# A change to a kernel

A Trainium2 kernel in raw Bass. Each change is traced through the code before it is run; then its result is given, and at the end why.

## The inputs

From the reference program:

~~~python
D_MODEL = 1024
BATCH = 1
SEQ = 512
DEPTH = 2
CHUNK = 64
Q_BLOCK = 128
ROPE_THETA = 10000.0
EPS = 1e-6
NEG_INF = -1e30
A_HEADS = 8
A_KV_HEADS = 2
A_HEAD_DIM = 64
A_WINDOW = 128
A_WIN_CHUNKS = A_WINDOW // CHUNK
MLA_HEADS = 8
MLA_Q_RANK = 256
MLA_KV_RANK = 128
MLA_NOPE = 64
MLA_ROPE = 32
MLA_V = 64
FOX_HEADS = 8
FOX_HEAD_DIM = 64
N_BRANCH = 3
BRANCH_WIDTH = 512
P_HEADS = 8
P_NKEYS = 128
P_EXPERTS = P_NKEYS * P_NKEYS
P_DKEY = 128
P_HALF = P_DKEY // 2
P_TOPK = 16
P_TOKEN_BLOCK = 128
IN_SIZES = (A_HEADS * A_HEAD_DIM, A_KV_HEADS * A_HEAD_DIM, A_KV_HEADS * A_HEAD_DIM,
            MLA_Q_RANK, MLA_KV_RANK, MLA_ROPE,
            FOX_HEADS * FOX_HEAD_DIM, FOX_HEADS * FOX_HEAD_DIM, FOX_HEADS * FOX_HEAD_DIM, FOX_HEADS,
            N_BRANCH * D_MODEL)
IN_COLS = sum(IN_SIZES)
kernel_name = "hybrid_chunk_causal_swa_mla_fox_peer"
~~~

The reference program's inputs, by name, type and shape:

~~~text
x: float32 [1, 512, 1024]
c: float32 [1, 1024]
w_ada: float32 [2, 1024, 6144]
b_ada: float32 [2, 6144]
norm1_g: float32 [2, 1024]
norm2_g: float32 [2, 1024]
w_in: float32 [2, 1024, 5800]
b_gate: float32 [2, 3072]
b_forget: float32 [2, 8]
swa_sink: float32 [2, 8]
swa_qnorm: float32 [2, 64]
swa_knorm: float32 [2, 64]
mla_q_norm: float32 [2, 256]
mla_w_q_up: float32 [2, 256, 768]
mla_kv_norm: float32 [2, 128]
mla_w_kv_up: float32 [2, 128, 1024]
mla_qnorm: float32 [2, 96]
mla_knorm: float32 [2, 96]
fox_qnorm: float32 [2, 64]
fox_knorm: float32 [2, 64]
w_branch: float32 [2, 3, 512, 1024]
w_out: float32 [2, 1024, 1024]
peer_w_q: float32 [2, 1024, 1024]
peer_sub_keys: float32 [2, 2, 128, 64]
peer_u: float32 [2, 16384, 1024]
peer_v: float32 [2, 16384, 1024]
~~~

## The kernel

This version passes the check below. Parts that the changes do not touch are left out, as marked.

~~~python
from contextlib import ExitStack
import numpy as np
import concourse.bass as bass
from concourse import mybir
F32 = mybir.dt.float32
F32R = mybir.dt.float32r
BF16 = mybir.dt.bfloat16
U32 = mybir.dt.uint32
ALU = mybir.AluOpType
ACT = mybir.ActivationFunctionType
AX = mybir.AxisListType
ds = bass.ds
# ... lines 13 to 31 left out
def ring(first, n):
    return [(first + i) % SLOTS for i in range(n)]
COLUMNS = {"query": 6, "select": 12, "route": 24, "rest": 8}
QUERY_TILES = 2
DOWN = 8
TILES = {
# ... lines 38 to 48 left out
    "rest": (1, [0, 1, 2, 3] * 2),
    "down": (KEYS // DOWN, [0, 1, 2, 3] * 2),
}
STAGES = ["ada", "norm1", "swa_kv", "swa", "mla_c", "mla", "fox", "gates", "w_out",
          "norm2", "query", "select", "route", "rest", "down",
          "picked", "early", "routed", "late", "summed"]
PHASES = ["ada", "norm1", "swa_kv", "swa", "mla_c", "mla", "fox", "gates", "w_out", "norm2", "experts"]
STEPS = {"ada": 2, "norm1": 1, "swa_kv": 1, "swa": PAIRS, "mla_c": 1, "mla": PAIRS, "fox": PAIRS,
         "gates": 4, "w_out": 2, "norm2": 1, "query": 4, "select": TT, "route": 2,
         "rest": 1, "down": KEYS // DOWN,
# ... lines 59 to 61 left out
for _name, _w in COLUMNS.items():
# ... lines 63 to 65 left out
EXPERT_STAGES = tuple(COLUMNS) + ("down",)
# ... lines 67 to 85 left out
    def __init__(self, sem, per_step, credit=8):
        self.sem = sem
# ... lines 88 to 94 left out
    def at(self, stage, layer, step, n):
        return layer * self.per_layer + step * self.per_step.get(stage, 0) + (self.base[stage] + n)
class Chain:
    def __init__(self, eng, own):
        self.eng, self.own = eng, own
    def begin(self, stage, layer, step, start=0):
# ... lines 101 to 109 left out
    def settle_for_search(self):
        self.settle()
        self.eng.sem_inc(self.held, 1)
# ... lines 113 to 121 left out
def build_trunk(nc, x_t, stream, vecs, consts, c_t, tab_u, tab_v, u_rows, v_rows, out_t, route_dram, act_dram, layers=LAYERS):
    stages = PHASES
    ctx = ExitStack()
    with ctx:
# ... lines 126 to 130 left out
        def signal(name, per_step, credit=8):
            signals.append(Signal(sem(name), per_step, credit))
            return signals[-1]
# ... lines 134 to 148 left out
        at = [0]
# ... lines 150 to 159 left out
        oT = [carve(4 * T, [4, T]) for _ in range(3)]
# ... lines 161 to 188 left out
        at[0] = shared
# ... lines 190 to 192 left out
        rest = carve(8 * 128, [8, 128])
# ... lines 194 to 202 left out
        at[0] = shared
        route = [carve(128 * TOKENS, [128, TOKENS]) for _ in range(2)]
# ... lines 205 to 226 left out
        u_parts = [sb("u_hi", [128, 4, 1024], F32R), sb("u_lo", [128, 4, 1024], F32R)]
# ... lines 228 to 252 left out
        tile_loaded = [signal(f"tile_loaded{s}", {n: 16 * k.count(s) for n, (_, k) in TILES.items()}, credit=0)
                       for s in range(SLOTS)]
        tile_used = signal("tile_used", {n: len(k) for n, (_, k) in TILES.items() if n not in EXPERT_STAGES}, credit=8)
        boundary = sem("boundary")
        held = sem("held")
# ... lines 258 to 260 left out
        stream_rstd = signal("stream_rstd", {"norm1": 1, "norm2": 1})
        stream_scaled = signal("stream_scaled", {"norm1": KT, "norm2": KT})
        tiles_n = {"swa_kv": 2, "swa": 1, "mla_c": 5, "mla": 5, "fox": 3}
        norms_n = {"swa_kv": 1, "swa": 1, "mla_c": 2, "mla": 4, "fox": 2}
        proj_ready = signal("proj_ready", {"mla_c": 1, "mla": 4, "swa": 1})
        proj_squared = signal("proj_squared", {"swa_kv": 1, "swa": 1, "mla_c": 3, "mla": 4, "fox": 2})
        proj_sums = signal("proj_sums", norms_n)
        sums_read = signal("sums_read", norms_n)
        proj_rstd = signal("proj_rstd", norms_n)
        proj_drained = signal("proj_drained", tiles_n)
        rotated = signal("rotated", {"swa_kv": 1, "swa": 1, "mla": 4})
        rotation_read = signal("rotation_read", {"swa_kv": 1, "swa": 1, "mla": 4})
        qk_ready = signal("qk_ready", {"swa": 1, "mla": 4, "swa_kv": 1})
        operands_installed = signal("operands_installed", {"swa": 1, "mla": 1, "fox": 1})
        values_installed = signal("values_installed", {"mla": 1, "fox": 1})
        U8 = {"swa": 8, "mla": 8, "fox": 8}
        scores_ready = signal("scores_ready", U8)
        max_ready = signal("max_ready", U8)
        probs_ready = signal("probs_ready", U8)
        probs_scaled = signal("probs_scaled", U8)
        probs_turned = signal("probs_turned", U8)
        turned_copied = signal("turned_copied", U8)
        unit_out = signal("unit_out", U8)
        pair_stored = signal("pair_stored", {"swa": 1, "mla": 1, "fox": 1})
        branch_ready = signal("branch_ready", {"gates": 3})
        bias_copied = signal("bias_copied", {"gates": 1})
        gate_h_hi_done = sem("gate_h_hi_done")
        gate_h_lo_done = sem("gate_h_lo_done")
        gate_hi_done = signal("gate_hi_done", {"gates": 6})
        gate_lo_done = signal("gate_lo_done", {"gates": 6})
        gate_open = signal("gate_open", {"gates": 6})
        branch_gated = signal("branch_gated", {"gates": 6})
        mixed = signal("mixed", {"w_out": 4})
        per_column = {n: len(TILES[n][1]) for n in COLUMNS}
        per_tile = {n: len(TILES[n][1]) for n in EXPERT_STAGES}
        col_hi = signal("col_hi", per_tile)
        col_lo = signal("col_lo", per_tile)
        col_done = signal("col_done", per_tile)
        col_read = signal("col_read", per_column)
        act_stored = [Signal(sem(f"act_stored{b}"), {n: 8 * w for n, w in COLUMNS.items()}, credit=16) for b in range(2)]
        key_scores = signal("key_scores", {"query": 2})
        key_scores_read = signal("key_scores_read", {"query": 2})
        pick_shifted = signal("pick_shifted", {"select": 1})
        pick_exp = signal("pick_exp", {"select": 1})
        picks_ready = signal("picks_ready", {"select": 3})
        picks_turned = signal("picks_turned", {"picked": 1})
        picks_copied = signal("picks_copied", {"picked": 1})
        Q = DENSE // 2 // 4
        QUADS = {}
        first = 0
        for n in range(COLUMNS["route"]):
            width = 0 if n >= 22 else 3 if n % 5 == 4 else 2
            QUADS[n] = list(range(first, first + width))
            first += width
        assert first == Q, first
        iota_placed = sem("iota_placed")
        onehots_i = signal("onehots_i", {"route": Q})
        onehots_g = signal("onehots_g", {"route": Q})
        route_product = signal("route_product", {"route": Q})
        route_copied = signal("route_copied", {"route": Q})
        route_stored = [Signal(sem(f"route_stored{b}"), {"route": 48}, credit=16) for b in range(2)]
        h_hi_done = sem("h_hi_done")
        h_lo_done = sem("h_lo_done")
        act_loaded = [signal(f"act_loaded{b}", {"down": 16}, credit=0) for b in range(2)]
        g_loaded = [signal(f"g_loaded{b}", {"down": 16}, credit=0) for b in range(2)]
        weighted = signal("weighted", {"down": DOWN})
        a_hi_done = signal("a_hi_done", {"down": DOWN})
        a_lo_done = signal("a_lo_done", {"down": DOWN})
        h_turned = sem("h_turned")
        rows_ready = sem("rows_ready")
        sparse_uses = {"early": 8, "routed": Q, "late": 8, "summed": 8}
        row_gathered = [signal(f"row_gathered{b}", {n: 16 * w // GATHERS for n, w in sparse_uses.items()}, credit=0)
                        for b in range(GATHERS)]
# ... lines 334 to 344 left out
        GATE_TILES = [0, 1, 3, 4, 6, 7]
        def enter(eng, stage, layer):
            eng.wait_ge(boundary, (layer * nstage + stages.index(stage)) * 4 + 1)
            eng.sem_inc(held, 1)
        def leave(eng):
            eng.drain().then_inc(boundary, 1)
        def tile(stage, layer, step, n):
            slots = TILES[stage][1]
            slot, turn = slots[n], slots[:n + 1].count(slots[n])
            loaded = tile_loaded[slot]
            return W[:, slot, :], loaded.sem, loaded.at(stage, layer, step, 16 * turn)
# ... lines 356 to 391 left out
        def column(stage, step, n):
            return step * COLUMNS[stage] + (FIRST_COLUMN[stage] + n - (QUERY_TILES if stage == "query" else 0))
        def gather_slot(k):
            return W[:, 4 + k % GATHERS, :] if k % GATHERS < 2 else gathered_rows[:, k % GATHERS - 2, :]
        def gather_place(k):
            for stage, first, steps, width in (("early", 0, 3, 8), ("routed", 24, 2, Q), ("late", 24 + 2 * Q, 1, 8),
                                               ("summed", SPARSE, 16, 8)):
                if k < first + steps * width:
                    return stage, (k - first) // width, (k - first) % width
# ... lines 401 to 405 left out
        def _(sp):
            sp.dma_start(C[:], consts).then_inc(consts_loaded, 16)
            sp.dma_start(xT[:], x_t).then_inc(x_loaded, 16)
            for b in range(2):
                sp.dma_start(spare[:, b, :], consts[:, 0:16]).then_inc(act_stored[b].sem, 16)
                sp.dma_start(spare[:, 2 + b, :], consts[:, 0:16]).then_inc(route_stored[b].sem, 16)
            with sp.Fori(0, layers) as layer:
                sp.dma_start(V[:], vecs[layer]).then_inc(vecs_loaded, 16)
                sp.dma_start(c_rows, c_t).then_inc(vecs_loaded, 16)
                tenant = {}
                count = 0
                for stage in [s for s in STAGES if s in TILES and s not in EXPERT_STAGES]:
                    steps, slots = TILES[stage]
                    before = [tenant[s] for s in slots if s in tenant]
                    if before:
                        sp.wait_ge(tile_used.sem, layer * tile_used.per_layer + (max(before) + 1))
                        sp.sem_inc(held, 1)
                    with sp.Fori(0, steps) as step:
                        for n, slot in enumerate(slots):
                            same = [i - len(slots) for i in range(len(slots)) if slots[i] == slot] + \
                                   [i for i in range(n) if slots[i] == slot]
                            if steps > 1 or same[-1] >= 0:
                                sp.wait_ge(tile_used.sem, tile_used.at(stage, layer, step, same[-1] + 1))
                            src = stream[layer * STREAM_TILES + step * len(slots) + (count + n)]
                            sp.dma_start(W[:, slot, :], src).then_inc(tile_loaded[slot].sem, 16)
                            tenant[slot] = tile_used.base[stage] + (steps - 1) * len(slots) + n
                    count += steps * len(slots)
                sp.wait_ge(tile_used.sem, layer * tile_used.per_layer + (max(tenant.values()) + 1))
                sp.sem_inc(held, 1)
                for stage in COLUMNS:
                    steps, slots = TILES[stage]
                    with sp.Fori(0, steps) as step:
                        for n, slot in enumerate(slots):
                            sp.wait_ge(col_lo.sem, col_lo.at(stage, layer, step, n + 1 - 4))
                            if is_query(stage, n):
                                src = stream[layer * STREAM_TILES + step * QUERY_TILES + (count + n)]
                            else:
                                src = tab_u[layer * KEYS + column(stage, step, n)]
                            sp.dma_start(W[:, slot, :], src).then_inc(tile_loaded[slot].sem, 16)
                def load_down(step):
                    for n, slot in enumerate(TILES["down"][1]):
                        h = n // 4
                        if n % 4 == 0:
                            sp.wait_ge(a_lo_done.sem, a_lo_done.at("down", layer, step, n + 4 - DOWN))
                            sp.dma_start(act_in[:, h].rearrange("p n t -> p (n t)"),
                                         act_dram[:, ds(step * (DOWN * DENSE) + n * DENSE, 4 * DENSE)]
                                         ).then_inc(act_loaded[h].sem, 16)
                            sp.dma_start(g_cur[:, h], route_dram[:, :, ds(step * (DOWN * TOKENS) + n * TOKENS, 4 * TOKENS)]
                                         ).then_inc(g_loaded[h].sem, 16)
                        sp.wait_ge(col_lo.sem, col_lo.at("down", layer, step, n + 1 - 4))
                        sp.dma_start(W[:, slot, :], tab_v[layer * KEYS + step * DOWN + n]).then_inc(tile_loaded[slot].sem, 16)
                for b in range(2):
                    sp.wait_ge(route_stored[b].sem, route_stored[b].at("route", layer, STEPS["route"] - 1, 48))
                    sp.wait_ge(act_stored[b].sem, act_stored[b].at("rest", layer, 0, 0))
                    sp.sem_inc(held, 1)
                load_down(0)
                with sp.Fori(1, 15) as step:
                    load_down(step)
                for b in range(2):
                    sp.wait_ge(act_stored[b].sem, act_stored[b].at("rest", layer, 0, 64))
                    sp.sem_inc(held, 1)
                load_down(15)
                sp.wait_ge(boundary, (layer + 1) * (nstage * 4) + 1)
                sp.sem_inc(held, 1)
            sp.dma_start(out_t, xT[:]).then_inc(out_stored, 16)
            sp.wait_ge(out_stored, 16)
        @block.tensor
        def _(pe):
            mm = nc.tensor.matmul
            def product3(out, w, a, first, last):
                mm(out, w[0], a[0], start=first, stop=False)
                mm(out, w[0], a[1], start=False, stop=False)
                return mm(out, w[1], a[0], start=False, stop=last)
            def load_wait(stage, layer, step, n):
                w, loaded, value = tile(stage, layer, step, n)
                pe.wait_ge(loaded, value)
                return w
            def project(out, w, act, width=128, off=0, pitch=128, kts=KT):
                for k in range(kts):
                    last = mm(out, w[:, k * pitch + off:k * pitch + off + width], act[:, k, :],
                              start=(k == 0), stop=(k == kts - 1))
                return last
            def release(stage, layer, step, m):
                pe.wait_ge(mod_summed.sem, mod_summed.at(stage, layer, step, m + 1))
                pe.sem_inc(tile_used.sem, 1)
            def stream_norm(stage, layer):
                enter(pe, stage, layer)
                for k in range(KT):
                    pe.wait_ge(squares.sem, squares.at(stage, layer, 0, k + 1))
                    mm(NS[:], cst("ones"), sq[:, k % 2, :], start=(k == 0), stop=(k == KT - 1)
                       ).then_inc(square_sums.sem, 1)
                leave(pe)
# ... lines 498 to 502 left out
            def norm_sums(stage, layer, step, u):
                tiles_, parts, _, _, _, ones, rot = norms(stage)[u]
                first = sum(len(x[0]) for x in norms(stage)[:u])
                for i, n in enumerate(tiles_):
                    pe.wait_ge(proj_squared.sem, proj_squared.at(stage, layer, step, first + i + 1))
                    if i == 0:
                        pe.wait_ge(sums_read.sem, sums_read.at(stage, layer, step, u))
                    last = mm(NS[0:parts, :], ones[0:parts, 0:parts], sq[0:parts, (first + i) % 2, :],
                              start=(i == 0), stop=(i == len(tiles_) - 1))
                last.then_inc(proj_sums.sem, 1)
            def norm_rotate(stage, layer, step, u):
                tiles_, parts, _, _, _, _, rot = norms(stage)[u]
# ... lines 515 to 627 left out
            def pairs(stage, layer):
                enter(pe, stage, layer)
                for _, part in prepare(stage, layer, 0, ("swa_kv", layer, 0, 2)):
# ... lines 631 to 637 left out
            with pe.Fori(0, layers) as layer:
# ... lines 639 to 673 left out
                if "gates" in stages:
                    enter(pe, "gates", layer)
                    pe.wait_ge(gate_h_lo_done, (layer + 1) * KT)
                    pe.sem_inc(held, 1)
# ... lines 678 to 702 left out
                if "experts" in stages:
                    enter(pe, "experts", layer)
                    def product(stage, step, n, first=False, quad=None):
                        pe.wait_ge(col_lo.sem, col_lo.at(stage, layer, step, n + 1))
# ... lines 707 to 711 left out
                        for k in range(KT):
                            if first:
                                pe.wait_ge(h_lo_done, layer * KT + (k + 1))
                                pe.sem_inc(held, 1)
                            last = product3(PS[6 + n % 2][:, 0:width],
                                            [u[:, u_buffer(stage, n), k * 128:(k + 1) * 128] for u in u_parts],
# ... lines 718 to 737 left out
                    def query(step, first=False):
                        for n in range(8):
                            product("query", step, n, first=first and n == 0)
                            if n in (2, 3):
                                score_keys(step, n - 2)
                    query(0, first=True)
                    with pe.Fori(1, STEPS["query"]) as step:
                        query(step)
                    def select(step, former=None):
                        for n in range(12):
                            product("select", step, n)
                            if n == 2 and former is not None:
                                turn_picks(former)
                    def turn_h():
                        pe.wait_ge(key_scores_read.sem, key_scores_read.at("query", layer, STEPS["query"] - 1, 2))
                        pe.sem_inc(held, 1)
                        for k in range(KT):
                            for p in range(2):
                                last = mm(pair[:, k * 128:(k + 1) * 128], h_parts[p][:, k, 0:SPARSE], ident_r[:],
                                          start=(p == 0), stop=(p == 1))
                        last.then_inc(h_turned, 1)
                    for n in range(12):
                        product("select", 0, n)
                        if n == 5:
                            turn_h()
                    select(1)
                    with pe.Fori(2, TT) as step:
                        select(step, step - 1)
                    def quad(step, q):
                        pe.wait_ge(onehots_i.sem, onehots_i.at("route", layer, step, q + 1))
                        pe.wait_ge(onehots_g.sem, onehots_g.at("route", layer, step, q + 1))
                        pe.wait_ge(route_copied.sem, route_copied.at("route", layer, step, q - 2))
                        for t in range(4):
                            last = mm(PS[q % 3][:, t * 128:(t + 1) * 128], oh_i[:, q % 4, t, :], oh_g[:, q % 4, t, :],
                                      start=True, stop=True)
                        last.then_inc(route_product.sem, 1)
                    turn_picks(TT - 1)
                    with pe.Fori(0, STEPS["route"]) as step:
                        for n in range(COLUMNS["route"]):
                            product("route", step, n, quad=quad)
                    for n in range(COLUMNS["rest"]):
                        product("rest", 0, n)
                    def outputs(step, first=False, last_step=False):
                        for j in range(DOWN):
                            pe.wait_ge(col_lo.sem, col_lo.at("down", layer, step, j + 1))
                            pe.wait_ge(a_lo_done.sem, a_lo_done.at("down", layer, step, j + 1))
                            opens, ends = first and j == 0, last_step and j == DOWN - 1
                            for i, bank in enumerate(DENSE_BANKS):
                                t0, d0 = i // 2 * 128, i % 2 * 512
                                if opens and i == 0:
                                    pe.wait_ge(route_copied.sem, route_copied.at("route", layer, STEPS["route"] - 1, Q))
                                    pe.sem_inc(held, 1)
                                if opens and i == 4:
                                    pe.wait_ge(col_read.sem, col_read.at("rest", layer, 0, 8))
                                    pe.sem_inc(held, 1)
                                last = product3(PS[bank][:], [a[:, j % 4, t0:t0 + 128] for a in a_parts],
                                                [v[:, j % 4, d0:d0 + 512] for v in u_parts], opens, ends)
                                if ends and i < 5:
                                    last.then_inc(y_ready, 1)
                            last.then_inc(col_done.sem, 1)
                    outputs(0, first=True)
                    with pe.Fori(1, STEPS["down"] - 1) as step:
                        outputs(step)
                    outputs(STEPS["down"] - 1, last_step=True)
                    pe.wait_ge(sparse_copied, layer + 1)
                    pe.sem_inc(held, 1)
                    for k in range(KT):
                        last = nc.tensor.transpose(pair[:, k * 128:(k + 1) * 128],
                                                   gathered_rows[:, 0, k * 128:(k + 1) * 128], cst("ident"))
                    last.then_inc(sparse_turned, 1)
                    for i, bank in enumerate(DENSE_BANKS):
                        pe.wait_ge(y_copied, layer * 6 + (i + 1))
                        pe.sem_inc(held, 1)
                        for c in range(4):
                            d0 = i % 2 * 512 + c * 128
                            last = nc.tensor.transpose(PS[bank][:, c * 128:(c + 1) * 128],
                                                       gathered_rows[:, 1 + i // 2, d0:d0 + 128], cst("ident"))
                        last.then_inc(y_turned, 1)
                    leave(pe)
        @block.scalar
        def _(act):
# ... lines 819 to 839 left out
            def squares_of(stage, layer, step, u):
                tiles_, parts, _, _, _, _, _ = norms(stage)[u]
                first = sum(len(x[0]) for x in norms(stage)[:u])
                for i, n in enumerate(tiles_):
                    square(stage, layer, step, n, parts, first + i)
            def log_mean(stage, layer, step, u):
                tiles_, parts, width, _, _, _, rot = norms(stage)[u]
# ... lines 847 to 863 left out
            def attention(stage, layer, step, beside=()):
# ... lines 865 to 880 left out
                for u in range(len(units) + 2):
# ... lines 882 to 885 left out
                    for _, part, n in [b for b in beside if b[0] == u]:
                        part(stage, layer, step + 1, n)
            def pairs(stage, layer):
                chain.begin(stage, layer, 0)
                for _, part, n in prepare(stage):
# ... lines 891 to 903 left out
            with act.Fori(0, layers) as layer:
# ... lines 905 to 911 left out
                for stage in ("swa_kv", "swa", "mla_c", "mla", "fox"):
# ... lines 913 to 917 left out
                    else:
# ... lines 919 to 923 left out
                        if stage == "mla_c":
# ... lines 925 to 927 left out
                            act.sem_inc(held, 1)
                        chain.end()
                    leave(act)
                if "gates" in stages:
# ... lines 932 to 934 left out
                    def lead_gate(step, g):
                        raw, loaded, value = tile("gates", layer, step, GATE_TILES[g])
# ... lines 937 to 939 left out
                        fn(gate_w[0][:, g % 2, :], raw, ACT.Copy).then_inc(gate_hi_done.sem, 1)
# ... lines 941 to 961 left out
                if "experts" in stages:
# ... lines 963 to 965 left out
                    def lead(stage, step, n):
                        raw, loaded, value = tile(stage, layer, step, n)
                        act.wait_ge(loaded, value)
                        act.wait_ge(col_done.sem, col_done.at(stage, layer, step, n - 3))
                        fn(u_parts[0][:, u_buffer(stage, n), :], raw, ACT.Copy).then_inc(col_hi.sem, 1)
# ... lines 971 to 986 left out
                    def columns(stage, step, first=False, former=None):
                        count = len(TILES[stage][1])
                        for n in range(count):
# ... lines 990 to 992 left out
                            elif stage == "query" and n < 2:
                                if not first:
# ... lines 995 to 999 left out
                    columns("query", 0, first=True)
# ... lines 1001 to 1021 left out
                    with act.Fori(0, STEPS["route"]) as step:
                        for n in range(COLUMNS["route"]):
# ... lines 1024 to 1027 left out
                    for n in range(COLUMNS["rest"]):
                        lead("rest", 0, n)
                        if n == 4:
                            act.wait_ge(row_used.sem, row_used.at("late", layer, 0, 8))
                            act.sem_inc(held, 1)
                            fn(dots, dots, ACT.Gelu).then_inc(sparse_gelu, 1)
                        read_column("rest", 0, n - 2)
                    def lead_down(step, j):
                        raw, loaded, value = tile("down", layer, step, j)
                        act.wait_ge(loaded, value)
                        act.wait_ge(col_done.sem, col_done.at("down", layer, step, j - 3))
                        fn(u_parts[0][:, j % 4, :], raw, ACT.Copy).then_inc(col_hi.sem, 1)
                    def round_weighted(step, j):
                        act.wait_ge(weighted.sem, weighted.at("down", layer, step, j + 1))
                        act.wait_ge(col_done.sem, col_done.at("down", layer, step, j - 3))
                        fn(a_parts[0][:, j % 4, :], act_in[:, j // 4, j % 4, :], ACT.Copy).then_inc(a_hi_done.sem, 1)
                    for n in range(2):
                        lead_down(0, n)
                        read_column("rest", 0, 6 + n)
                    for b in range(2):
                        act.wait_ge(route_stored[b].sem, route_stored[b].at("route", layer, STEPS["route"] - 1, 48))
                        act.sem_inc(held, 1)
                    def splits(step, last=False):
                        for j in range(DOWN):
                            if j + 2 < DOWN:
                                lead_down(step, j + 2)
                            elif not last:
                                lead_down(step + 1, j + 2 - DOWN)
                            round_weighted(step, j)
                    with act.Fori(0, STEPS["down"] - 1) as step:
                        splits(step)
                    splits(STEPS["down"] - 1, last=True)
                    act.wait_ge(row_used.sem, row_used.at("summed", layer, STEPS["summed"] - 1, 8))
                    act.sem_inc(held, 1)
                    for i, bank in enumerate(DENSE_BANKS):
                        if i < 5:
                            act.wait_ge(y_ready, layer * 5 + (i + 1))
                        else:
                            act.wait_ge(col_done.sem, col_done.at("down", layer, STEPS["down"] - 1, DOWN))
                        act.sem_inc(held, 1)
                        fn(gathered_rows[:, 1 + i // 2, i % 2 * 512:i % 2 * 512 + 512], PS[bank][:], ACT.Copy
                           ).then_inc(y_copied, 1)
                    for b in range(2):
                        act.wait_ge(act_stored[b].sem, act_stored[b].at("rest", layer, 0, 64))
                        act.sem_inc(held, 1)
                    leave(act)
        @block.gpsimd
        def _(pool):
# ... lines 1076 to 1079 left out
            with pool.Fori(0, layers) as layer:
                for stage in stages:
                    enter(pool, stage, layer)
                    if stage == "gates":
                        with pool.Fori(0, 4) as step:
                            for g in range(6):
                                pool.wait_ge(gate_hi_done.sem, gate_hi_done.at("gates", layer, step, g + 1))
                                raw, _, _ = tile("gates", layer, step, GATE_TILES[g])
                                nc.gpsimd.tensor_tensor(gate_w[1][:, g % 2, :], raw, gate_w[0][:, g % 2, :].bitcast(F32),
                                                        ALU.subtract).then_inc(gate_lo_done.sem, 1)
                    if stage == "experts":
                        def lower(part, step, n):
                            pool.wait_ge(col_hi.sem, col_hi.at(part, layer, step, n + 1))
                            raw, _, _ = tile(part, layer, step, n)
                            b = u_buffer(part, n)
                            nc.gpsimd.tensor_tensor(u_parts[1][:, b, :], raw, u_parts[0][:, b, :].bitcast(F32),
                                                    ALU.subtract).then_inc(col_lo.sem, 1)
                        def gather(k):
                            where, at_step, i = gather_place(k)
                            pool.wait_ge(row_used.sem, row_used.at(where, layer, at_step, i + 1 - GATHERS))
                            pool.sem_inc(held, 1)
                            nc.gpsimd.indirect_dma_start(
                                gather_slot(k), None, u_rows if k < SPARSE else v_rows,
                                bass.IndirectOffsetOnAxis(ap=row[:, k % SPARSE:k % SPARSE + 1], axis=0)
                            ).then_inc(row_gathered[k % GATHERS].sem, 16)
                        with pool.Fori(0, STEPS["query"]) as step:
                            for n in range(8):
                                lower("query", step, n)
                        for n in range(12):
                            lower("select", 0, n)
                        pool.wait_ge(rows_ready, (layer + 1) * 2)
                        pool.sem_inc(held, 1)
                        for step in range(1, TT):
                            for n in range(12):
                                lower("select", step, n)
                                if n < 8:
                                    gather(8 * (step - 1) + n)
                        upcoming = 24
                        for c in range(2 * COLUMNS["route"] + COLUMNS["rest"]):
                            if c < 2 * COLUMNS["route"]:
                                lower("route", c // COLUMNS["route"], c % COLUMNS["route"])
                            else:
                                lower("rest", 0, c - 2 * COLUMNS["route"])
                            for _ in range(4 if c == 0 else 2):
                                if upcoming < SPARSE + 6:
                                    gather(upcoming)
# ... lines 1126 to 1132 stand in the diff
                    leave(pool)
        @block.vector
        def _(dve):
            chain = Chain(dve, vector_chain)
            chain.held = held
            stt, tt, ts = nc.vector.scalar_tensor_tensor, nc.vector.tensor_tensor, nc.vector.tensor_scalar
            def modulation(stage, layer, step, n, m):
                w, loaded, value = tile(stage, layer, step, n)
                dve.wait_ge(loaded, value)
                dve.wait_ge(mod_summed.sem, mod_summed.at(stage, layer, step, m))
                stt(mod_product, w, 1.0, c_silu, ALU.mult, ALU.mult, accum_out=mod_sum[:, m:m + 1]
                    ).then_inc(mod_summed.sem, 1)
            def add_bias(stage, layer, step, first):
                dve.wait_ge(mod_summed.sem, mod_summed.at(stage, layer, step, KT))
                chunk = ds((step + first) * KT, KT)
                chain.link(tt(modT[:, chunk], mod_sum, V[:, chunk], ALU.add))
            def stream_norm(stage, layer):
                enter(dve, stage, layer)
                chain.begin(stage, layer, 0)
                n1 = stage == "norm1"
                g = gain[:, 0:KT] if n1 else gain[:, KT:2 * KT]
                sc = modT[:, KT:2 * KT] if n1 else modT[:, 4 * KT:5 * KT]
                chain.link(stt(g, sc, 1.0, vec("norm1" if n1 else "norm2"), ALU.add, ALU.mult))
                dve.wait_ge(stream_rstd.sem, stream_rstd.at(stage, layer, 0, 1))
                for k in range(KT):
                    stt(hT[:, k, :], xT[:, k, :], g[:, k:k + 1], rstd[:, 0, :], ALU.mult, ALU.mult
                        ).then_inc(stream_scaled.sem, 1)
                chain.end()
                leave(dve)
            def gain_and_rms(stage, layer, step, u):
                tiles_, parts, _, gains, dests, _, rot = norms(stage)[u]
                dve.wait_ge(proj_rstd.sem, proj_rstd.at(stage, layer, step, u + 1))
                for n, g, dst in zip(tiles_, gains, dests):
# ... lines 1166 to 1168 left out
            def rotation(stage, layer, step, u):
                tiles_, parts, _, _, dests, _, rot = norms(stage)[u]
# ... lines 1171 to 1173 left out
                chain.mark(tt(rope[0:parts, 0, :], qn[0:parts, u % 2, :], cst("cos_" + rot)[0:parts, :], ALU.mult))
                dve.wait_ge(rotated.sem, rotated.at(stage, layer, step, u + 1))
                tt(rope[0:parts, 1, :], P0[n % 2][0:parts, :], cst("sin_" + rot)[0:parts, :], ALU.mult
# ... lines 1177 to 1179 left out
                tt(dests[0][0:parts, :], rope[0:parts, 0, :], rope[0:parts, 1, :], ALU.add
# ... lines 1181 to 1216 left out
            def attention(stage, layer, step, o, beside=()):
# ... lines 1218 to 1229 left out
                def scale(u):
# ... lines 1231 to 1234 left out
                    if stage == "swa":
                        chain.link(tt(total, total, stat[:, 16 + u:17 + u], ALU.add))
# ... lines 1237 to 1240 left out
                for u in range(len(units) + 1):
                    if u < len(units):
                        maxi(u)
                        for _, part, n in [b for b in beside if b[0] == u]:
# ... lines 1245 to 1249 left out
                if beside:
                    install(stage, layer, step + 1)
                    for _, part, n in [b for b in beside if b[0] == len(units)]:
# ... lines 1253 to 1260 left out
            def pairs(stage, layer, o):
                links = PREPARE_LINKS[stage]
                chain.begin(stage, layer, 0)
                for _, part, n in prepare(stage):
# ... lines 1265 to 1278 left out
            with dve.Fori(0, layers) as layer:
                if "ada" in stages:
                    enter(dve, "ada", layer)
                    dve.wait_ge(cond_sigmoid, layer + 1)
                    tt(c_silu, c_rows, c_silu, ALU.mult).then_inc(cond_ready, 1)
                    dve.wait_ge(cond_ready, layer + 1)
                    dve.sem_inc(held, 1)
# ... lines 1286 to 1294 left out
                for stage in ("swa_kv", "swa", "mla_c", "mla", "fox"):
# ... lines 1296 to 1300 left out
                    else:
# ... lines 1302 to 1308 left out
                        if stage == "mla_c":
# ... lines 1310 to 1317 left out
                            chain.link(stt(fgt[0:8, 3, :], fgt[0:8, 0, :], 0.0, fgt[0:8, 2, :], ALU.min, ALU.subtract))
# ... lines 1319 to 1325 left out
                if "gates" in stages:
                    enter(dve, "gates", layer)
                    for k in range(KT):
                        dve.wait_ge(gate_h_hi_done, layer * KT + (k + 1))
                        tt(gate_h[1][:, k, :], hT[:, k, :], gate_h[0][:, k, :].bitcast(F32), ALU.subtract
                           ).then_inc(gate_h_lo_done, 1)
                    with dve.Fori(0, 4) as step:
# ... lines 1333 to 1335 left out
                        for g in range(6):
# ... lines 1337 to 1342 left out
                            tt(gated[:, g % 2, :], sig[:, g % 2, :], PS[2 + g % 2][:], ALU.mult).then_inc(branch_gated.sem, 1)
                            dve.wait_ge(branch_gated.sem, branch_gated.at("gates", layer, step, g + 1))
                            y = mixT[:, ds(2 * step + e, 1), :].rearrange("p a t -> p (a t)")
                            if i == 1:
                                chain.link(tt(gated[:, g % 2, :], gated[:, g % 2, :], gated[:, (g - 1) % 2, :], ALU.add))
                            if i == 2:
                                chain.link(tt(y, gated[:, g % 2, :], gated[:, (g - 1) % 2, :], ALU.add))
# ... lines 1350 to 1362 left out
                if "experts" in stages:
                    enter(dve, "experts", layer)
                    for k in range(KT):
                        dve.wait_ge(h_hi_done, layer * KT + (k + 1))
                        tt(h_parts[1][:, k, :], hT[:, k, :], h_parts[0][:, k, :].bitcast(F32), ALU.subtract
                           ).then_inc(h_lo_done, 1)
                    with dve.Fori(0, 4) as step:
                        chain.begin("query", layer, step)
                        for e in range(2):
# ... lines 1372 to 1375 left out
                            dve.sem_inc(held, 1)
                            for t, c in cells:
                                s, v, _ = cell(t, c)
                                chain.mark(nc.vector.max(v[:, 0:8], s))
                            chain.settle_for_search()
                            for n, (t, c) in enumerate(cells):
                                s, v, x = cell(t, c)
                                chain.mark(nc.vector.match_replace(rest[:, n, :], v[:, 0:8], s, LOWEST))
                                chain.mark(nc.vector.max_index(x[:, 0:8], v[:, 0:8], s))
                            chain.settle_for_search()
                            for n, (t, c) in enumerate(cells):
                                s, v, x = cell(t, c)
                                chain.mark(nc.vector.max(v[:, 8:16], rest[:, n, :]))
                            chain.settle_for_search()
                            for n, (t, c) in enumerate(cells):
                                s, v, x = cell(t, c)
                                chain.mark(nc.vector.max_index(x[:, 8:16], v[:, 8:16], rest[:, n, :]))
# ... lines 1393 to 1417 left out
                    def select(step, former=None, sparse=()):
# ... lines 1419 to 1421 left out
                        chain.link(tt(cand.rearrange("p h (a b) -> p h a b", a=16),
                                      sv[:, :, 0, :].unsqueeze(3).broadcast_to([128, HEADS, 16, 16]),
                                      sv[:, :, 1, :].unsqueeze(2).broadcast_to([128, HEADS, 16, 16]), ALU.add))
                        dve.sem_inc(held, 1)
# ... lines 1426 to 1440 left out
                        tt(top, top, esum[:, 1, :].unsqueeze(2).broadcast_to([128, HEADS, 16]), ALU.subtract
# ... lines 1442 to 1447 left out
                        for half in range(2):
                            chain.link(tt(onehot16, pos_f[:, half, :].unsqueeze(2).broadcast_to([128, 128, 16]),
                                          cst("iota")[:, 0:16].unsqueeze(1).broadcast_to([128, 128, 16]), ALU.is_equal))
                            o4 = onehot16.rearrange("p (h k) c -> p h k c", h=HEADS)
                            chain.link(tt(o4, o4, si[:, :, half, :].unsqueeze(2).broadcast_to([128, HEADS, 16, 16]),
# ... lines 1453 to 1459 left out
                        elif step == 0:
                            stt(row_f, pick[:, 0, :], float(KEYS), pick[:, 1, :], ALU.mult, ALU.add).then_inc(rows_ready, 1)
                            dve.wait_ge(rows_ready, layer * 2 + 1)
                            dve.sem_inc(held, 1)
# ... lines 1464 to 1469 left out
                        tt(pick[:, 2, :].rearrange("p (h k) -> p h k", h=HEADS), top,
# ... lines 1471 to 1474 left out
                    dve.sem_inc(held, 1)
                    nc.vector.tensor_copy(share, pick[:, 2, :]).then_inc(sparse_weights, 1)
                    dve.wait_ge(h_turned, layer + 1)
                    dve.sem_inc(held, 1)
# ... lines 1479 to 1481 left out
                    dve.sem_inc(held, 1)
                    for step in range(2):
                        for q in range(Q):
                            if step == 0 and q == 2:
                                copy_picks(TT - 1)
                                dve.wait_ge(picks_copied.sem, picks_copied.at("picked", layer, 2, 1))
                                dve.sem_inc(held, 1)
                            elif step == 0 and q == 0:
                                dve.wait_ge(picks_copied.sem, picks_copied.at("picked", layer, 1, 1))
                                dve.sem_inc(held, 1)
# ... lines 1492 to 1494 left out
                            tt(oh_i[:, q % 4], pickT[:, 0, four:four + 4].unsqueeze(2).broadcast_to([128, 4, 128]),
                               iota.unsqueeze(1).broadcast_to([128, 4, 128]), ALU.is_equal).then_inc(onehots_i.sem, 1)
                            for t in range(4):
                                last = ts(oh_g[:, q % 4, t, :], iota, pickT[:, 1, four + t:four + t + 1],
                                          pickT[:, 2, four + t:four + t + 1], ALU.is_equal, ALU.mult)
                            last.then_inc(onehots_g.sem, 1)
                            sparse_up(24 + Q * step + q)
                    for k in range(24 + 2 * Q, SPARSE):
                        sparse_up(k)
                    dve.wait_ge(row_used.sem, row_used.at("late", layer, 0, 8))
                    dve.sem_inc(held, 1)
                    nc.vector.memset(pair[:], 0.0).then_inc(sparse_weights, 1)
                    dve.wait_ge(sparse_gelu, layer + 1)
                    dve.sem_inc(held, 1)
                    tt(weight, dots, share, ALU.mult).then_inc(sparse_weights, 1)
                    dve.wait_ge(sparse_weights, (layer + 1) * 3)
                    dve.sem_inc(held, 1)
                    def sparse_down(step, j):
                        landed = row_gathered[j % GATHERS]
                        dve.wait_ge(landed.sem, landed.at("summed", layer, step, 16))
                        dve.wait_ge(row_used.sem, row_used.at("summed", layer, step, j))
                        stt(pair[:], gather_slot(j), weight[:, ds(step * 8 + j, 1)], pair[:], ALU.mult, ALU.add
                            ).then_inc(row_used.sem, 1)
                    def weigh(step, j):
                        h = j // 4
                        if j % 4 == 0:
                            dve.wait_ge(act_loaded[h].sem, act_loaded[h].at("down", layer, step, 16))
                            dve.wait_ge(g_loaded[h].sem, g_loaded[h].at("down", layer, step, 16))
                        a3 = act_in[:, h, j % 4, :].rearrange("p (g t) -> p g t", t=TOKENS)
                        tt(a3, a3, g_cur[:, h, :, (j % 4) * TOKENS:(j % 4 + 1) * TOKENS], ALU.mult).then_inc(weighted.sem, 1)
                    def split(step, last_step=False):
                        for j in range(DOWN):
                            a = act_in[:, j // 4, j % 4, :]
                            if j + 1 < DOWN:
# ... lines 1529 to 1534 stand in the diff
                               ).then_inc(a_lo_done.sem, 1)
                    weigh(0, 0)
                    with dve.Fori(0, STEPS["down"] - 1) as step:
                        split(step)
                    split(STEPS["down"] - 1, last_step=True)
                    dve.wait_ge(row_used.sem, row_used.at("summed", layer, STEPS["summed"] - 1, 8))
                    dve.sem_inc(held, 1)
                    nc.vector.tensor_copy(gathered_rows[:, 0, :], pair[:]).then_inc(sparse_copied, 1)
                    def add_output(k, t0, y):
                        x = xT[:, k, t0:t0 + 128]
                        stt(x, y, modT[:, 5 * KT + k:5 * KT + k + 1], x, ALU.mult, ALU.add)
                    dve.wait_ge(sparse_turned, layer + 1)
                    dve.sem_inc(held, 1)
                    for k in range(KT):
                        add_output(k, 0, pair[:, k * 128:(k + 1) * 128])
                    for i, bank in enumerate(DENSE_BANKS):
                        dve.wait_ge(y_turned, layer * 6 + (i + 1))
                        dve.sem_inc(held, 1)
                        for c in range(4):
                            add_output(i % 2 * 4 + c, SPARSE + i // 2 * 128, PS[bank][:, c * 128:(c + 1) * 128])
                    leave(dve)
    assert not MISCOUNTED, MISCOUNTED
def lay_constants():
    c = np.zeros((128, CONST_COLS), np.float32)
    def put(name, a):
        a = np.asarray(a, np.float32)
        c[:a.shape[0], CONST[name][0]:CONST[name][0] + a.shape[1]] = a
    put("ident", np.eye(128))
    b = np.zeros((128, 128))
    b[:64, :64] = b[64:, 64:] = 1
    put("block64", b)
    put("ones", np.ones((128, 128)))
# ... lines 1567 to 1696 left out
def build(nc, arrays, **options):
# ... lines 1698 to 1700 left out
    route = nc.dram_tensor("route_scratch", (128, DENSE // TOKENS, 128 * TOKENS), F32, kind="Internal").ap()
# ... lines 1702 to 1704 left out
~~~

## The check

Each version is built for the chip and then run in the instruction-level simulator with its race detector on. The run must end, and the outputs must be finite and agree with the reference within bounds. A version can fail by a data race, a semaphore race, a deadlock, NaN or inf, wrong values, a read of memory that it has not written, or a refusal by the build. The simulator fills memory that was never written with NaN and refuses most reads of bytes that still belong to an earlier tile. The race detector takes semaphore waits and drains, with what follows from them, as order. Queue order serves between TensorE's matmuls and transposes, except in the row-tile case below; on another engine it does not order a compute instruction's write after an earlier compute instruction's read, whatever the distance. It also counts as data races, when nothing orders them, two engines on one PSUM bank and 32-partition quadrant, reads included; two matmuls from different row tiles of one tiling mode into one bank and quadrant; and two Pool instructions in which different Q7 cores both read or both write the same 16 partitions, the cores being counted from each operand's start partition. A wait on an engine's compute instruction covers its earlier compute instructions. Most reads of SBUF or PSUM bytes last written under another tensor's name are refused, padding included.

## Change 1, to the kernel above

~~~diff
--- before.py
+++ after.py
@@ -1126,7 +1126,8 @@
                                     upcoming += 1
                         assert upcoming == SPARSE + 6
                         for j in range(KEYS):
-                            lower("down", j // DOWN, j % DOWN)
+                            pool.wait_ge(col_lo.sem, col_lo.at("down", layer, j // DOWN, j % DOWN))
+                            pool.sem_inc(held, 1)
                             if upcoming < 2 * SPARSE:
                                 gather(upcoming)
                                 upcoming += 1
@@ -1529,6 +1530,10 @@
                                 weigh(step, j + 1)
                             elif not last_step:
                                 weigh(step + 1, 0)
+                            dve.wait_ge(col_hi.sem, col_hi.at("down", layer, step, j + 1))
+                            raw, _, _ = tile("down", layer, step, j)
+                            tt(u_parts[1][:, j % 4, :], raw, u_parts[0][:, j % 4, :].bitcast(F32), ALU.subtract
+                               ).then_inc(col_lo.sem, 1)
                             sparse_down(step, j)
                             dve.wait_ge(a_hi_done.sem, a_hi_done.at("down", layer, step, j + 1))
                             tt(a_parts[1][:, j % 4, :], a, a_parts[0][:, j % 4, :].bitcast(F32), ALU.subtract
~~~

### Trace

1. The diff, hunk by hunk.
   - Pool, `down` loop over 128 `j`: `lower("down", ...)` goes; a wait on `col_lo` at `down` index `j % DOWN` and an increment of `held` come in. `gather(upcoming)` stays.
   - DVE, `split`: between `weigh` and `sparse_down` come a wait on `col_hi` at `j + 1`, then a subtract `W[:, slot, :]` minus `u_parts[0][:, j % 4, :]` into `u_parts[1][:, j % 4, :]`, incrementing `col_lo`.

2. Is the new operand set legal? The three operands are SBUF tiles of 128 partitions by 1024, starting at partition 0. The DVE already does the same kind of subtract with a bitcast input and an `a_parts[1]` output. VectorE may read and write SBUF, so nothing is refused here.

3. Are the bytes written before the DVE reads them? `lead_down` waits for `tile_loaded`, then writes `u_parts[0]` and increments `col_hi`. The DVE's wait for `j + 1` covers both the DMA and the rounding. The removed Pool call waited on the same `col_hi` value.

4. Can the DVE overwrite `u_parts[1]` while the PE still reads it? For `j = 0` the former user of buffer 0 is rest column 4. `lead_down(0, 0)` waits `col_done` at -3, which is rest column 4 done (5 of 8). For `j = 5` it waits for down column 1. `col_hi` carries that order to the DVE. Reuse of W is held by the SP wait `col_lo.at("down", ..., n + 1 - 4)`, which now covers the DVE read.

5. Does the new cross-engine path form a cycle? DVE trip 0 needs `col_hi` 1, which ACT gives before any `round_weighted`. Trip 3 calls `weigh(step, 4)`, whose load the SP issues after tile 3, with `col_lo` at down 0. Trip 7 calls `weigh(step + 1, 0)`, where the SP needs `col_lo` 4 (tile 7) and `a_lo_done` 4 of this step, both already given.
   Middle trip 60: ACT's lead of column 60 needs column 56 done, which needs `a_lo_done` for it, from DVE trip 56.
   On Pool, trip `j` waits for `j` down columns lowered and issues gather 134 + j. `assert upcoming == SPARSE + 6` with `SPARSE` 128 fixes that start, and `sparse_down` of trip `j` needs gather 128 + j, issued at Pool trip `j - 6`. That trip waits for only `j - 6` lowerings. The last trip, 127, ends the same way, so no cycle appears.

6. Who now increments `col_lo`? Pool does for query, select, route and rest; the DVE does for down. Let B be the value at the start of rest. Pool gives B+1 to B+8 and the DVE B+9 onward, provided the DVE's first increment comes after Pool's eighth. What orders that?

7. The main waits of the DVE before its first subtract.
   - `row_gathered` for gathers up to 127: Pool issues 4 at `c = 0` and 2 per later column, so the count reaches 128 at `c = 50`, after rest column 2.
   - `row_used` late 8 is the DVE's own. `sparse_gelu` comes from ACT at rest `n == 4`.
   - `act_loaded` and `g_loaded` for `h = 0`: the SP issues them before its first down-tile wait; the route waits ahead of them ask nothing of rest columns.
   - `col_hi` down 1: ACT has led all eight rest columns and called `read_column("rest", 0, 5)`, which by its place follows column 5's product at best. That brings rest lowers 0 to 5. The SP's tile 0 wait asks only B+5.
   None of these covers Pool's `lower("rest", 0, 6)` or `lower("rest", 0, 7)`. ACT's later `read_column("rest", 0, 6)` and `7` come after `lead_down(0, 0)` has already incremented `col_hi`.

8. What can follow? Suppose Pool has completed seven rest lowers, `col_lo` = B+7, and is still inside the eighth. The DVE may complete down column 0's subtract and bring `col_lo` to B+8. The PE's `product("rest", 0, 7)` waits exactly for B+8 and would read `u_parts[1]` buffer 3 before Pool has written it. Before the change one in-order engine made all these increments.

9. Does Pool's new wait close it? At `j = 0` it asks B+8, but it holds only Pool's gathers, not the DVE. It could itself be met by the DVE's increment. At the layer's end `leave` and `enter` on `boundary` order the DVE's last down increments before Pool's next query ones, so that hand-over closes.

10. Weighing: legality, buffer reuse, the gathers and liveness hold. The hand-over of `col_lo` from Pool to DVE between rest and down has no ordering wait. Its first form is a wait, B+8 at the PE, that increments of two engines can meet; a stale read of `u_parts[1]` is the consequence behind it. The likely report is a semaphore race. Timing could hide the bad read, but the missing order is present on every schedule.

Verdict before the run: it fails with a semaphore race (chance of passing: 14 in 100).

### Result

The version failed with a semaphore race.

~~~text
SemaphoreRace: DVE (I-16936) increments semaphore 150:col_lo from 144 to 145 and is not ordered after SP (I-17436)'s wait for it >= 143, which can be met by Pool (I-12044) (incremented it to 143) and also by this update: on hardware the wait may pass after either.
~~~

## Trying a fix

Steps 6 to 8 found it. With B+8 = 144, Pool's increment to 143 is its seventh rest lowering, SP's wait for 143 guards down tile 2, and DVE's 144 to 145 is down column 0. DVE needs to wait for Pool's eighth rest increment first.

~~~diff
--- before.py
+++ after.py
@@ -1539,4 +1539,6 @@
                             tt(a_parts[1][:, j % 4, :], a, a_parts[0][:, j % 4, :].bitcast(F32), ALU.subtract
                                ).then_inc(a_lo_done.sem, 1)
+                    dve.wait_ge(col_lo.sem, col_lo.at("rest", layer, 0, 8))
+                    dve.sem_inc(held, 1)
                     weigh(0, 0)
                     with dve.Fori(0, STEPS["down"] - 1) as step:
~~~

The wait for 144 puts every down increment of the DVE after all eight rest increments of Pool, hence after those that the SP and PE waits count. Pool's rest lowerings need only sparse work that the DVE has already finished, and no down product, so no cycle appears. The boundary orders the hand-over back. The remaining risk is a fault hidden behind the first, since the trace found buffers, gathers and later waits sound. Chance of passing: 88 in 100.

The patched version passed the check.

The run confirms that the added wait clears the race; the patched version was not run on a chip. It cures the fault. "Pool's rest lowerings need only sparse work" is too narrow: `lower` waits on `col_hi`, which also needs tile loads and earlier products. Standing before `weigh(0, 0)`, the wait also holds the first weighings behind Pool's last rest lowerings; the order is needed only before the first subtract.

## Why change 1 failed

The rule is the checker's: an increment that a wait did not count is safe when it is ordered after that wait, or after the increments that the wait counted. The message names an increment of the DVE and a wait of the SP for which neither holds. Before the change Pool made all the increments, and its own order supplied the second case for the waits of both the SP and the PE.

On a chip (not run) the SP could then load down tile 2 into slot 2 while Pool still reads rest column 6 there. The Trainium skill's overview says engines run in parallel and synchronize only through semaphores, so harm is possible, depending on timing.

The trace in hindsight. The forecast before the first run was right, and steps 6 and 7 decided it. Step 10 is false in "Its first form is a wait, B+8 at the PE": the message names the SP's wait for B+7 = 143. Step 4's "Reuse of W is held by the SP wait" and step 10's "buffer reuse" among the things that hold are also false at the hand-over, where the DVE's increment could meet that SP wait while Pool still reads slot 2. Step 8's PE wait at 144 was open to the same fault, though the run did not report it. In the patched version the DVE's increments come after those that this wait and Pool's own wait at 144 count, which also settles step 9's doubt. The other recounted numbers hold. Step 7's use of `read_column` rested on left-out lines, hedged by "at best".

To carry over. When work moves to another engine midway through a counted semaphore, list every wait near the hand-over, including those with negative offsets that still look back at the old engine's counts, and check that the new engine's first increment is ordered after each, or after the increments that each one counts.
